# A change to a kernel

A Trainium2 kernel in Tile. Each change is traced through the code before it is run; then its result is given, and at the end why.

## The inputs

From the reference program:

~~~python
D_MODEL = 1024
BATCH = 1
SEQ = 512
DEPTH = 1
PLE_DIM = 256
NSA_HEADS = 8
NSA_GROUPS = 2
NSA_HPG = NSA_HEADS // NSA_GROUPS
HEAD_DIM = 64
CMP_LEN = 32
CMP_STRIDE = 16
CMP_HIDDEN = 256
SEL_LEN = 64
SEL_TOP = 16
WINDOW = 512
Q_BLOCK = 128
FORCE_SCORE = 1e4
CONV_CH = 512
CONV_WIDTH = 31
D_FF = 2816
FFN_CONV_WIDTH = 3
EPS = 1e-6
NEG = -1e30
NSA_Q = NSA_HEADS * HEAD_DIM
NSA_KV = 3 * 2 * NSA_GROUPS * HEAD_DIM
NSA_GATE = 3 * NSA_HEADS
CONV_IN = 2 * CONV_CH
MERGE = 2 * D_MODEL
N_IN = NSA_Q + NSA_KV + NSA_GATE + CONV_IN + MERGE
IN_SPLITS = (NSA_Q, NSA_Q + NSA_KV, NSA_Q + NSA_KV + NSA_GATE, NSA_Q + NSA_KV + NSA_GATE + CONV_IN)
DEPTH_2 = 2
N_MIXERS = 2
N_HEADS = 16
HEAD_DIM_2 = D_MODEL // N_HEADS
CONV_WIDTH_2 = 3
D_FF_2 = 4 * D_MODEL
N_ATTN = (DEPTH_2 + 1) // 2
N_CONV = DEPTH_2 // 2
RMS_EPS = 1e-6
NEG_INF = -1e30
_drawn_inputs = setup_inputs
def setup_inputs(seed=0):
    out = dict(first_inputs(seed))
    for name, value in second_inputs(seed + 1).items():
        if name != "x":
            out[name + "_2"] = value
    return out
def setup_inputs(seed=0):
    import zlib
    import numpy as np
    out = dict(_drawn_inputs(seed))
    spreads = {}
    factors = {'cmp_pos_k': 64.0,
     'cmp_pos_v': 8.0,
     'conv_b': 2.876,
     'conv_ln_b': 5.488,
     'b_conv_out': 3.117,
     'ffn_conv_b': 2.696,
     'g_ple': 5.619}
    for name, (base, spread) in spreads.items():
        noise = np.random.default_rng([zlib.crc32(name.encode()), seed]).standard_normal(out[name].shape)
        drawn = base * np.exp(spread * noise) if base else spread * noise
        out[name] = __import__('jax').numpy.asarray(drawn.astype(out[name].dtype))
    for name, factor in factors.items():
        out[name] = (out[name] * factor).astype(out[name].dtype)
    return out
~~~

## The kernel

This version passes the check below. Parts that the changes do not touch are left out, as marked.

~~~python
import math
from collections import deque
from contextlib import ExitStack, contextmanager
import numpy as np
import concourse.bacc as bacc
import concourse.bass as bass
import concourse.tile as tile
from concourse import bass_utils, mybir
from concourse._compat import with_exitstack
F32 = mybir.dt.float32
F32R = mybir.dt.float32r
I32 = mybir.dt.int32
AF = mybir.ActivationFunctionType
OP = mybir.AluOpType
PSUM = bass.MemoryType.PSUM
P = 128
T = 512
NQ = T // P
D = 1024
KD = D // P
DH = 64
HEADS = 8
HPG = 4
HEADS2 = 16
PLE = 256
CONV = 512
CW = 31
CT = CONV // P
DFF = 2816
NFF = DFF // P
DFF2 = 4096
HID = 8
NCMP = 31
CMP_HID = 256
CHUNK = 1024
LOOK = 3
EPS = 1e-6
BIG = 1e30
def _units(name, tiles, ks, group=1):
    out = []
    for i in range(0, len(tiles), group):
        for k in ks:
            for m in tiles[i : i + group]:
                out.append((name, k, m * P, P))
    return out
K8 = list(range(KD))
FIRST = 4
def weight_plan():
    p = []
    p += _units("conv_in", [0, 4, 1, 5], K8, 4)
    p += _units("kv", [0, 1], K8)
    p += _units("conv_in", [2, 6, 3, 7], K8, 1)
    p += [("cmp_k1", k, 0, CMP_HID) for k in range(16)]
    p += _units("kv", [2], K8)
    p += [("cmp_v1", k, 0, CMP_HID) for k in range(16)]
    p += _units("kv", [3], K8)
    p += [("vg", k, 0, 280) for k in K8]
    p += [("cmp_" + n + "2", k, 0, DH) for n in "kv" for k in range(2)]
    p += _units("q", [0], K8)
    for i in range(HPG):
        p += _units("ga", [2 * i], K8)
        if i + 1 < HPG:
            p += _units("q", [i + 1], K8)
        p += _units("ga", [2 * i + 1], K8)
        p += _units("gb", [i], K8)
    for m in range(KD):
        if m >= HPG:
            p += _units("gb", [m], K8)
        p += _units("nsa_out", [m], range(HPG))
    p += _units("conv_out", range(KD), range(CT))
    p += _units("w_out", range(KD), K8)
    for c0 in range(0, NFF, HID):
        js = list(range(c0, min(NFF, c0 + HID)))
        for j in js:
            p += _units("up", [j, NFF + j], K8)
        p += _units("down", range(KD), js)
    for m in range(KD):
        p += _units("ple_gate", [m], K8)
        p += _units("ple", [m], range(2))
    for layer in range(2):
        if layer == 0:
            fv = lambda g: [("fox_v", k, g * 256 + (16 if g else 0), 256 if g else 272) for k in K8]
            p += fv(0) + fv(1)
# ... lines 84 to 113 left out
def plan_chunks(plan):
    chunks, place, col, used = [], [], 0, CHUNK
    for i, (_, _, _, w) in enumerate(plan):
        if used + w > (CHUNK // 2 if len(chunks) < 3 else CHUNK):
            chunks.append([col, 0])
            used = 0
        place.append((len(chunks) - 1, used))
        used += w
        col += w
        chunks[-1][1] = used
    return chunks, place, col
VEC = {}
def _vec_layout():
    col = 0
    for name, n in (
        ("g_mix", 8), ("conv_w", CT * CW), ("conv_b", CT), ("ln_g", CT), ("ln_b", CT), ("b_co", 8),
        ("g_ffn", 8), ("fcw", 44 * 3), ("fcb", 44), ("g_ple", 8), ("g_final", 8), ("ng", 96),
        ("scw", 24), ("pos_k", 32), ("pos_v", 32), ("b_f", HEADS2),
    ):
        VEC[name] = (col, n)
        col += n
    return col
NVEC = _vec_layout()
class Line:
    def __init__(self):
        self.items = []
    def at(self, time, fn, *args):
        self.items.append((time, len(self.items), fn, args))
    def stream(self, units, t0, t1):
        total = sum(w for u in units for w, _ in u)
        done = 0
        for u in units:
            for w, fn in u:
                self.at(t0 + (t1 - t0) * done / total, fn)
                done += w
    def run(self):
        for _, _, fn, args in sorted(self.items, key=lambda i: i[:2]):
            fn(*args)
class Net:
    def __init__(self, ctx, tc, xT, pT, wall, vec, cst, out):
        self.tc, self.nc = tc, tc.nc
        self.d = dict(xT=xT, pT=pT, wall=wall, vec=vec, cst=cst, out=out)
        pool = lambda name, bufs, **kw: ctx.enter_context(tc.tile_pool(name=name, bufs=bufs, **kw))
        self.ctx = ctx
        self.const = pool("const", 1)
        self.wf = pool("wf", 2)
        self.wr = pool("wr", 3)
# ... lines 161 to 165 left out
        self.ps = pool("ps", 2, space=PSUM)
# ... lines 167 to 173 left out
    def pools(self, **bufs):
        with ExitStack() as st:
            for name, n in bufs.items():
                setattr(self, name, st.enter_context(self.tc.tile_pool(name=name, bufs=n)))
            yield
    def big(self, dt=F32R, name="b"):
        return self.pb.tile([P, T], dt, tag="b", name=name)
    def kt(self, dt=F32R, name="k", shape=None):
        return self.pk.tile(shape or [P, T], dt, tag="k", name=name)
    def et(self, dt):
        return self.pe.tile([P, T], dt, tag="e", name="e")
    def tmp(self, dt=F32, shape=None, name="t"):
        return self.pt.tile(shape or [P, T], dt, tag="t", name=name)
    def small(self, w, dt=F32, tag="s"):
        return self.ps_s.tile([P, w], dt, tag=f"{tag}{w}", name=f"s{w}", bufs=4 if tag == "e" else 2)
    def psum(self, tag=None, shape=None):
        if tag is None:
            tag = ("mm", "S", "T", "O")[self.turn % 4]
            self.turn += 1
        return self.ps.tile(shape or [P, T], F32, tag=tag, name="p" + tag)
    def v(self, name, i=0, n=1):
        c = VEC[name][0] + i
        return self.vec[:, c : c + n]
    def prep(self, j):
        if j >= len(self.chunks) or j in self.ready:
            return
        nc = self.nc
        c0, w = self.chunks[j]
        wf = self.wf.tile([P, CHUNK], F32, tag="wf", name="wf")
        nc.sync.dma_start(wf[:, :w], self.d["wall"][:, c0 : c0 + w])
        wh = self.wr.tile([P, CHUNK], F32R, tag="wh", name="wh")
        wl = self.wr.tile([P, CHUNK], F32R, tag="wl", name="wl")
        nc.scalar.activation(wh[:, :w], wf[:, :w], AF.Copy)
        nc.vector.tensor_tensor(out=wl[:, :w], in0=wf[:, :w], in1=wh[:, :w].bitcast(F32), op=OP.subtract)
        self.ready[j] = (wh, wl)
    def take(self, name, k, c0, w):
        assert self.plan[self.pos] == (name, k, c0, w), (self.plan[self.pos], (name, k, c0, w))
        j, o = self.place[self.pos]
        if o == 0:
            self.prep(j)
            self.prep(j + LOOK)
            self.ready.pop(j - 1, None)
        self.pos += 1
        wh, wl = self.ready[j]
        return wh[:, o : o + w], wl[:, o : o + w]
    def mm3(self, out, w, x, start, stop):
        mm = self.nc.tensor.matmul
        mm(out, w[0], x[0], start=start, stop=False)
        mm(out, w[1], x[0], start=False, stop=False)
        mm(out, w[0], x[1], start=False, stop=stop)
    def unit(self, name, m, xs, evac, ks=None):
        ks = ks if ks is not None else list(range(len(xs)))
        st = {}
        def piece(i, k):
            if i == 0:
                st["p"] = self.psum("mm")
            w = self.take(name, k, m * P, P)
            self.mm3(st["p"], w, xs[i], i == 0, i == len(ks) - 1)
            if i == len(ks) - 1:
                evac(st["p"])
        return [(1, lambda i=i, k=k: piece(i, k)) for i, k in enumerate(ks)]
    def gemm(self, name, tiles, xs, ks=None, tag=None):
        ks = ks if ks is not None else list(range(len(xs)))
        ps = [self.psum(tag) for _ in tiles]
        for i, k in enumerate(ks):
            for m, p in zip(tiles, ps):
                w = self.take(name, k, m * P, P)
                self.mm3(p, w, xs[i], i == 0, i == len(ks) - 1)
        return ps
    def split(self, src, h, l, scale=None):
        nc = self.nc
        if scale is None:
            nc.scalar.activation(h, src, AF.Copy)
            nc.vector.tensor_tensor(out=l, in0=src, in1=h.bitcast(F32), op=OP.subtract)
        else:
            nc.scalar.activation(h, src, AF.Copy, scale=scale)
            nc.vector.scalar_tensor_tensor(
                out=l, in0=src, scalar=scale, in1=h.bitcast(F32), op0=OP.mult, op1=OP.subtract
            )
    def split_x(self, k, g):
        h = self.px.tile([P, T], F32R, tag="x", name="xh")
        l = self.px.tile([P, T], F32R, tag="x", name="xl")
        self.split(self.h[k], h, l, g)
        return h, l
    def split_b(self, src, scale=None):
        h, l = self.big(), self.big()
        self.split(src, h, l, scale)
        return h, l
    def token_sum(self, acc, n):
        p = self.psum("T", [P, NQ])
        for q in range(NQ):
            self.nc.tensor.matmul(p[:, q : q + 1], acc[:, q * P : (q + 1) * P], self.ones[n], start=True, stop=True)
        return p
# ... lines 267 to 280 left out
    def spread(self, y, tag="T"):
        p = self.psum(tag)
        for q in range(NQ):
            self.nc.tensor.matmul(
                p[:, q * P : (q + 1) * P], y[:, q : q + 1].to_broadcast([P, P]), self.ident, start=True, stop=True
            )
        return p
    def spread_sb(self, y):
        p = self.spread(y)
        r = self.pr.tile([P, T], F32, tag="R", name="R")
        self.nc.scalar.activation(r, p, AF.Copy)
        return r
    def square_sum(self, tiles, scale=None):
        nc = self.nc
        acc = None
        for k, t in enumerate(tiles):
            s = self.tmp(name="sq")
            nc.scalar.activation(s, t, AF.Square, **({} if scale is None else {"scale": scale[k]}))
            if acc is None:
                acc = s
            else:
                nc.vector.tensor_tensor(out=acc, in0=acc, in1=s, op=OP.add)
        return acc
    def pre_norm(self, gname, i0=0):
        xs = [self.split_x(k, self.v(gname, i0 + k)) for k in range(KD)]
        return xs, *self.factors()
    def factors(self):
        r = self.rsqrt(self.token_sum(self.square_sum(self.h), D))
        return r, self.spread_sb(r)
    def fill(self, n=1):
        for _ in range(n):
            if self.fills:
                self.fills.popleft()()
    def attend(self, line, u, o, ins, first, last, gate=None):
# ... lines 315 to 317 left out
        def logits(q):
            if q == 0:
                st["p"] = self.pp.tile([P, 1280], F32, tag="P", name="P")
                st["mn"], st["sm"], st["rc"] = (self.small(NQ, tag=t) for t in ("mn", "sm", "rc"))
            qa, ka, qb, kb, _ = ins()
            w = (q + 1) * P
            s = self.psum("S")
            nc.tensor.matmul(s[:, :w], qa[:, q * P : w], ka[:, :w], start=True, stop=False)
            nc.tensor.matmul(s[:, :w], qb[:, q * P : w], kb[:, :w], start=False, stop=True)
            pq = st["p"][:, off[q] : off[q] + w]
            nc.vector.tensor_tensor_reduce(
                out=pq, in0=s[:, :w], in1=self.mask[:, T - w :], scale=1.0, scalar=BIG,
                op0=OP.add, op1=OP.min, accum_out=st["mn"][:, q : q + 1],
            )
            nc.scalar.activation(
                pq, pq, AF.Exp, bias=st["mn"][:, q : q + 1], scale=-1.0, accum_out=st["sm"][:, q : q + 1]
            )
        def norm():
            rc = st["rc"]
            nc.vector.reciprocal(rc, st["sm"])
            if gate is not None:
                nc.vector.tensor_tensor(out=rc, in0=rc, in1=gate, op=OP.mult)
            for q in range(NQ):
                pq = st["p"][:, off[q] : off[q] + (q + 1) * P]
                nc.scalar.activation(pq, pq, AF.Copy, scale=rc[:, q : q + 1])
        def turn(k):
            w = T - k * P
            t = self.psum("T")
            for q in range(k, NQ):
                nc.tensor.transpose(
                    t[:, (q - k) * P : (q - k + 1) * P], st["p"][:, off[q] + k * P : off[q] + (k + 1) * P], self.ident
                )
            ph, pl = self.tmp(F32R), self.tmp(F32R)
            nc.scalar.activation(ph[:, :w], t[:, :w], AF.Copy)
            nc.vector.tensor_tensor(out=pl[:, :w], in0=t[:, :w], in1=ph[:, :w].bitcast(F32), op=OP.subtract)
            st[k] = ph[:, :w], pl[:, :w]
        def product(k):
            ph, pl = st.pop(k)
            v = ins()[4](k)
            nc.tensor.matmul(o()[:, k * P :], v, ph, start=first and k == 0, stop=False)
            nc.tensor.matmul(o()[:, k * P :], v, pl, start=False, stop=last and k == NQ - 1)
        a, b, c = self.stages
        for i in range(NQ):
            line.at(u + i * a, logits, i)
            line.at(u + b + i * 0.25, turn, i)
            line.at(u + b + c + i * 0.25, product, i)
        line.at(u + 3 * a + 0.1, norm)
        return u + b + c + 0.76
    def evac_o(self, o, dst):
        t = self.tmp(name="ot")
        self.nc.scalar.activation(t[:DH, :], o[DH:, :], AF.Copy)
        self.nc.vector.tensor_tensor(out=dst, in0=o[:DH, :], in1=t[:DH, :], op=OP.add)
    def q_pair(self, ps, R, second):
        nc = self.nc
        t = self.tmp(name="tq")
        nc.vector.scalar_tensor_tensor(out=t, in0=ps, scalar=-(DH**-0.5), in1=R, op0=OP.mult, op1=OP.mult)
        a, b = self.kt(), self.kt()
        lo, hi = slice(0, DH), slice(DH, P)
        nc.scalar.activation(a[lo, :], t[lo, :], AF.Copy)
        nc.scalar.activation(b[hi, :], t[hi, :], AF.Copy)
        nc.vector.tensor_tensor(out=a[hi, :], in0=t[lo, :], in1=a[lo, :].bitcast(F32), op=OP.subtract)
        nc.vector.tensor_tensor(out=b[lo, :], in0=t[hi, :], in1=b[hi, :].bitcast(F32), op=OP.subtract)
        if not second:
            return a, b
        a2, b2 = self.big(), self.big()
        for t2 in (a2, b2):
            nc.gpsimd.memset(t2[DH : DH + 2, :].bitcast(F32), 1.0)
        nc.scalar.activation(a2[lo, :], t[lo, :], AF.Copy)
        nc.scalar.activation(b2[lo, :], t[hi, :], AF.Copy)
        return a, b, a2, b2
    def load(self):
        nc, d = self.nc, self.d
        one = self.small(1, tag="w")
        nc.vector.memset(one, 1.0)
        nc.scalar.activation(one, one, AF.Exp)
        self.vec = self.const.tile([P, NVEC], F32, tag="vec", name="vec")
        self.h = []
        for k in range(KD):
            t = self.const.tile([P, T], F32, tag=f"h{k}", name=f"h{k}")
            nc.sync.dma_start(t, d["xT"][k * P : (k + 1) * P, :])
            self.h.append(t)
            if k == 0:
                nc.scalar.dma_start(self.vec, d["vec"])
            if k in (0, 2, 4, 6):
                self.prep(k // 2)
        c = self.const.tile([P, NCST], F32, tag="cst", name="cst")
        nc.gpsimd.dma_start(c, d["cst"])
        self.ident = c[:, :P]
        self.mask = c[:, P : P + T]
        self.tri = c[:, P + T : 2 * P + T]
        o = 2 * P + T
        self.cmask = c[:, o : o + NQ * 32].rearrange("p (q c) -> p q c", q=NQ)
        self.cones = c[:, o + NQ * 32 : o + 2 * NQ * 32].rearrange("p (q c) -> p q c", q=NQ)
        self.ones = {}
        for n in (1, D, CONV):
            t = self.const.tile([P, 1], F32, tag=f"one{n}", name=f"one{n}")
            nc.vector.memset(t, 1.0 / n)
            self.ones[n] = t
    def conv_gate(self, i, pv, pg, R):
        nc = self.nc
        t, u = self.tmp(), self.tmp()
        nc.vector.tensor_tensor(out=t, in0=pg, in1=R, op=OP.mult)
        nc.scalar.activation(t, t, AF.Tanh, scale=0.5)
        nc.vector.scalar_tensor_tensor(out=u, in0=pv, scalar=0.5, in1=R, op0=OP.mult, op1=OP.mult)
        c = self.pv.tile([P, CW - 1 + T], F32, tag="v", name="c")
        nc.vector.memset(c[:, : CW - 1], 0.0)
        nc.vector.scalar_tensor_tensor(out=c[:, CW - 1 :], in0=t, scalar=1.0, in1=u, op0=OP.add, op1=OP.mult)
        return c
    def conv_taps(self, i, c):
        nc = self.nc
        a = self.pq.tile([P, T], F32, tag="a", name="acc", bufs=4)
        w = lambda j: self.v("conv_w", i * CW + j)
        nc.scalar.activation(a, c[:, :T], AF.Identity, scale=w(0), bias=self.v("conv_b", i))
        def tap(j):
            ins = nc.vector.scalar_tensor_tensor(
                out=a, in0=c[:, j : j + T], scalar=w(j), in1=a, op0=OP.mult, op1=OP.add
            )
            self.tc.keep_in_program_order(ins)
        for j in range(1, CW):
            self.fills.append(lambda j=j: tap(j))
        return a
    def conv_norm(self):
        nc = self.nc
        def mean_of(tiles):
            a = self.tmp()
            nc.vector.tensor_tensor(out=a, in0=tiles[0], in1=tiles[1], op=OP.add)
            for t in tiles[2:]:
                nc.vector.tensor_tensor(out=a, in0=a, in1=t, op=OP.add)
            return self.token_sum(a, CONV)
        m = self.small(NQ, tag="m")
        nc.vector.tensor_copy(m, mean_of(self.acc))
        mb = self.spread(m)
        for a in self.acc:
            nc.vector.tensor_tensor(out=a, in0=a, in1=mb, op=OP.subtract)
        r = self.spread_sb(self.rsqrt(self.token_sum(self.square_sum(self.acc), CONV)))
        ys = []
        for i, a in enumerate(self.acc):
            nc.vector.tensor_tensor(out=a, in0=a, in1=r, op=OP.mult)
            nc.scalar.activation(a, a, AF.Identity, scale=self.v("ln_g", i), bias=self.v("ln_b", i))
            t = self.tmp()
            nc.scalar.activation(t, a, AF.Tanh, scale=0.5)
            nc.vector.scalar_tensor_tensor(out=a, in0=t, scalar=1.0, in1=a, op0=OP.add, op1=OP.mult)
            if i < 3:
                y = self.pp.tile([P, 1280], F32R, tag="P", name="y")
                h, l = y[:, :T], y[:, T : 2 * T]
            else:
                h, l = self.kt(), self.kt()
            self.split(a, h, l, 0.5)
            ys.append((h, l))
        return ys
    def keys(self, ps, R):
        nc = self.nc
        t = self.tmp(name="tk")
        nc.vector.tensor_tensor(out=t, in0=ps, in1=R, op=OP.mult)
        out = []
        for g in range(2):
            own, other = slice(g * DH, (g + 1) * DH), slice((1 - g) * DH, (2 - g) * DH)
            k1, k2 = self.big(), self.big()
            nc.scalar.activation(k1[own, :], t[own, :], AF.Copy)
            nc.scalar.activation(k1[other, :], t[own, :], AF.Copy)
            nc.vector.tensor_tensor(out=k2[own, :], in0=t[own, :], in1=k1[own, :].bitcast(F32), op=OP.subtract)
            nc.vector.tensor_tensor(out=k2[other, :], in0=t[own, :], in1=k1[own, :].bitcast(F32), op=OP.subtract)
            out.append((k1, k2))
        return out
    def compress(self, n, t):
        nc = self.nc
        pos = VEC["pos_" + n][0]
        dat = self.pp.tile([P, 16 * 62], F32, tag="P", name="dat")
# ... lines 486 to 527 left out
    def gelu2(self, u, z):
        nc = self.nc
        c = math.sqrt(2.0 / math.pi)
        nc.scalar.activation(u, z, AF.Square, scale=math.sqrt(c * 0.044715))
        nc.vector.scalar_tensor_tensor(out=u, in0=u, scalar=c, in1=z, op0=OP.add, op1=OP.mult)
        nc.scalar.activation(u, u, AF.Tanh)
        nc.vector.scalar_tensor_tensor(out=u, in0=u, scalar=1.0, in1=z, op0=OP.add, op1=OP.mult)
    def compressed(self, hk, hv):
        nc = self.nc
        p = self.psum("O", [DH, 64])
        for i in range(2):
            self.mm3(p[:, :62], self.take("cmp_k2", i, 0, DH), hk[i], i == 0, i == 1)
        self.kc = []
        lo, hi = slice(0, DH), slice(DH, P)
        for g in range(2):
            k1 = self.const.tile([P, 32], F32R, tag=f"kc1{g}", name="kc1")
            k2 = self.const.tile([P, 32], F32R, tag=f"kc2{g}", name="kc2")
            nc.vector.memset(k1.bitcast(F32), 0.0)
            nc.vector.memset(k2.bitcast(F32), 0.0)
            c = slice(g * NCMP, (g + 1) * NCMP)
            src = p[:, c]
            nc.scalar.activation(k1[lo, :NCMP], src, AF.Copy)
            nc.scalar.activation(k1[hi, :NCMP], src, AF.Copy)
            for s in (lo, hi):
                nc.vector.tensor_tensor(
                    out=k2[s, :NCMP], in0=src, in1=k1[lo, :NCMP].bitcast(F32), op=OP.subtract
                )
            self.kc.append((k1, k2))
        w = [self.take("cmp_v2", i, 0, DH) for i in range(2)]
        self.vc = []
        for g in range(2):
            p = self.psum("O", [32, DH])
            c = slice(g * NCMP, (g + 1) * NCMP)
            mm = nc.tensor.matmul
            for i in range(2):
                h, l = hv[i][0][:, c], hv[i][1][:, c]
                mm(p[:NCMP, :], h, w[i][0], start=i == 0, stop=False)
                mm(p[:NCMP, :], l, w[i][0], start=False, stop=False)
                mm(p[:NCMP, :], h, w[i][1], start=False, stop=i == 1)
            z = self.const.tile([DH, P], F32R, tag=f"vc{g}", name="vc")
            nc.vector.memset(z.bitcast(F32), 0.0)
            rows = slice(g * 32, g * 32 + NCMP)
            nc.scalar.activation(z[rows, :DH], p[:NCMP, :], AF.Copy)
            t = self.tmp(name="vt")
            nc.vector.tensor_copy(t[:NCMP, :DH], z[rows, :DH].bitcast(F32))
            nc.vector.tensor_tensor(out=z[rows, DH:], in0=p[:NCMP, :], in1=t[:NCMP, :DH], op=OP.subtract)
            self.vc.append(z)
# ... lines 575 to 588 left out
                mm(p, xl[:, s], w[0], start=False, stop=False)
                mm(p, xh[:, s], w[1], start=False, stop=k == KD - 1 and q % n == n - 1)
            if k == KD - 1:
                for q, p in enumerate(st):
                    evac(q, p, r[:, q : q + 1])
        return [(2, lambda k=k: piece(k)) for k in range(KD)]
    def values(self, *args):
        for _, fn in self.values_unit(*args):
            fn()
    def split_v(self, p, r):
        nc = self.nc
        v = self.big(name="V")
        vv = v.rearrange("p (h c) -> p h c", h=4)
        src = p.rearrange("p (h c) -> p h c", h=4)
        nc.scalar.activation(vv[:, :, :DH], src, AF.Copy, scale=r)
        nc.vector.scalar_tensor_tensor(
            out=vv[:, :, DH:], in0=src, scalar=r, in1=vv[:, :, :DH].bitcast(F32), op0=OP.mult, op1=OP.subtract
        )
        return v
    def compressed_logits(self, i, qs, st):
        nc = self.nc
        s = self.psum("S", [P, NQ * 64])
        sv = s.rearrange("p (q h c) -> p q h c", q=NQ, h=2)
        for q in range(NQ):
            for g in range(2):
                for j in range(2):
                    nc.tensor.matmul(
                        sv[:, q, g, :], qs[g][:, q * P : (q + 1) * P], self.kc[g][j], start=j == 0, stop=j == 1
                    )
        e = self.tmp(name="ec")
        e = e[:, : NQ * 64]
        ev = e.rearrange("p (q h c) -> p q h c", q=NQ, h=2)
        e8 = e.rearrange("p (a c) -> p a c", c=32)
        bc = lambda m: m.unsqueeze(2).to_broadcast([P, NQ, 2, 32])
        nc.vector.tensor_tensor(out=ev, in0=sv, in1=bc(self.cmask), op=OP.add)
        mn, sm = self.small(8, tag="mn"), self.small(8, tag="sm")
        nc.vector.tensor_reduce(out=mn, in_=e8, op=OP.min, axis=mybir.AxisListType.X)
        wide = lambda m: m.unsqueeze(2).to_broadcast([P, 8, 32])
        nc.vector.tensor_tensor(out=e8, in0=e8, in1=wide(mn), op=OP.subtract)
        nc.scalar.activation(e, e, AF.Exp, scale=-1.0)
        nc.vector.tensor_reduce(out=sm, in_=e8, op=OP.add, axis=mybir.AxisListType.X)
        nc.vector.reciprocal(sm, sm)
        gates = self.gates.rearrange("p q (t g i) -> p q t g i", t=3, g=2)[:, :, 0, :, i]
        smv = sm.rearrange("p (q h) -> p q h", q=NQ)
        nc.vector.tensor_tensor(out=smv, in0=smv, in1=gates, op=OP.mult)
        nc.vector.tensor_tensor(out=e8, in0=e8, in1=wide(sm), op=OP.mult)
        nc.vector.tensor_tensor(out=ev, in0=ev, in1=bc(self.cones), op=OP.mult)
        st[i] = e
    def compressed_turn(self, i, st):
        nc = self.nc
        e = st[i]
        t = self.psum("T")
        for q in range(NQ):
            nc.tensor.transpose(t[:DH, q * P : (q + 1) * P], e[:, q * 64 : (q + 1) * 64], self.ident)
        ph, pl = self.kt(), self.kt()
        nc.scalar.activation(ph[:DH, :], t[:DH, :], AF.Copy)
        nc.vector.tensor_tensor(out=pl[:DH, :], in0=t[:DH, :], in1=ph[:DH, :].bitcast(F32), op=OP.subtract)
        st[i] = ph, pl
    def mixer(self):
        nc = self.nc
        self.load()
        xs = [self.split_x(k, self.v("g_mix", k)) for k in range(KD)]
        p0 = self.gemm("conv_in", [0, 4, 1, 5], xs)
        r, R = self.factors()
        self.acc = []
        for i in range(2):
            self.acc.append(self.conv_taps(i, self.conv_gate(i, p0[2 * i], p0[2 * i + 1], R)))
        kv = []
        for m in range(2):
            p, = self.gemm("kv", [m], xs)
            t = self.kt(F32, name="kvc")
            nc.vector.tensor_tensor(out=t, in0=p, in1=R, op=OP.mult)
            kv.append(t)
            self.fill(4)
        for i in (2, 3):
            pv, = self.gemm("conv_in", [i], xs)
            pg, = self.gemm("conv_in", [4 + i], xs)
            self.acc.append(self.conv_taps(i, self.conv_gate(i, pv, pg, R)))
            self.fill(6)
        kk, hid = [], []
        for n in range(2):
            hid.append(self.compress("kv"[n], kv[n]))
            p, = self.gemm("kv", [2 + n], xs)
            kk.append(self.keys(p, R))
            self.fill(6)
        self.gates = self.const.tile([P, NQ, 24], F32, tag="gates", name="gates")
        rh = self.small(NQ, tag="rh")
        nc.vector.tensor_scalar(rh, r, 0.5, None, op0=OP.mult)
        vs = []
        def evac(q, p, rq):
            vs.append(self.split_v(p[:, :256], rq))
            g = self.gates[:, q, :]
            nc.scalar.activation(g, p[:, 256:], AF.Tanh, scale=rh[:, q : q + 1])
            nc.vector.tensor_scalar(g, g, 0.5, 0.5, op0=OP.mult, op1=OP.add)
        self.values("vg", 0, xs, r, 280, evac, ["mm", "mm", "S", "S"])
        self.compressed(*hid)
        os, ga, gb, qs, pcs = {}, [], [], {}, {}
        def evac_q(i, p):
            qs[i] = self.q_pair(p, R, False)
        def gate(p, to, tile):
            nc.vector.tensor_tensor(out=tile, in0=p, in1=R, op=OP.mult)
            nc.scalar.activation(tile, tile, AF.Tanh, scale=0.5)
            to.append(tile)
        def evac_ga(p):
            gate(p, ga, self.big(F32, name="ga"))
        def evac_gb(p):
            while len(self.fills) > (CT - 1 - len(gb)) * (CW - 1):
                self.fill(1)
            gate(p, gb, self.pv.tile([P, CW - 1 + T], F32, tag="v", name="gb")[:, :T])
        def head(line, i, g):
            st = {}
            def o():
                if "o" not in st:
                    st["o"] = self.psum("O")
                return st["o"]
            def end():
                ph, pl = pcs[i]
                nc.tensor.matmul(o(), self.vc[g], ph[:DH, :], start=False, stop=False)
                nc.tensor.matmul(o(), self.vc[g], pl[:DH, :], start=False, stop=True)
                if g == 0:
                    os[i] = self.big(F32, name="o")
                self.evac_o(o(), os[i][g * DH : (g + 1) * DH, :])
            for t in range(2):
                k1, k2 = kk[t][g]
                vt = [v[:, (t * 2 + g) * P : (t * 2 + g + 1) * P] for v in vs]
                ins = lambda k1=k1, k2=k2, vt=vt: (qs[i][g], k1, qs[i][g], k2, lambda q: vt[q])
                gates = self.gates[:, :, (1 + t) * 8 + g * 4 + i]
                e = self.attend(line, 4 * i + 2 * g + t, o, ins, t == 0, False, gates)
            line.at(e, end)
        line = Line()
        self.stages = 0.25, 1.4, 0.45
        for _, fn in self.unit("q", 0, xs, lambda p: evac_q(0, p)):
            fn()
        units = []
        for i in range(HPG):
            units.append(self.unit("ga", 2 * i, xs, evac_ga))
            if i + 1 < HPG:
                units.append(self.unit("q", i + 1, xs, lambda p, i=i + 1: evac_q(i, p)))
            units.append(self.unit("ga", 2 * i + 1, xs, evac_ga))
            units.append(self.unit("gb", i, xs, evac_gb))
            line.at(4 * i + 0.1, lambda i=i: self.compressed_logits(i, qs[i], pcs))
            line.at(4 * i + 1.2, lambda i=i: self.compressed_turn(i, pcs))
            for g in range(2):
                head(line, i, g)
        line.stream(units, 0.0, 17.0)
        for n in range(len(self.fills)):
            line.at(n * 17.0 / len(self.fills) + 0.01, self.fill)
        line.run()
        os = [os[i] for i in range(HPG)]
        os = [self.split_b(o) for o in os]
        self.fill(len(self.fills))
        for m in range(KD):
            if m >= HPG:
                p, = self.gemm("gb", [m], xs)
                gate(p, gb, self.big(F32, name="gb"))
            p, = self.gemm("nsa_out", [m], os)
            nc.vector.scalar_tensor_tensor(out=ga[m], in0=ga[m], scalar=1.0, in1=p, op0=OP.add, op1=OP.mult)
        cs = self.conv_norm()
        us = []
        for m in range(KD):
            p, = self.gemm("conv_out", [m], cs)
            u = self.tmp()
            nc.scalar.activation(u, p, AF.Identity, bias=self.v("b_co", m))
            nc.vector.scalar_tensor_tensor(out=u, in0=gb[m], scalar=1.0, in1=u, op0=OP.add, op1=OP.mult)
            nc.vector.tensor_tensor(out=u, in0=u, in1=ga[m], op=OP.add)
            h = self.px.tile([P, T], F32R, tag="x", name="uh")
            l = self.px.tile([P, T], F32R, tag="x", name="ul")
            self.split(u, h, l, 0.5)
            us.append((h, l))
        for m in range(KD):
            p, = self.gemm("w_out", [m], us)
            nc.vector.tensor_tensor(out=self.h[m], in0=self.h[m], in1=p, op=OP.add)
    def ffn(self):
        nc = self.nc
        xs, r, R = self.pre_norm("g_ffn")
        def conv(p, j):
            v = self.pv.tile([P, CW - 1 + T], F32, tag="v", name="v")
            nc.vector.memset(v[:, :2], 0.0)
            nc.vector.tensor_tensor(out=v[:, 2 : T + 2], in0=p, in1=R, op=OP.mult)
            y = self.tmp()
            nc.scalar.activation(y, v[:, 2 : T + 2], AF.Identity, scale=self.v("fcw", 3 * j + 2), bias=self.v("fcb", j))
            for s in (1, 0):
                nc.vector.scalar_tensor_tensor(
                    out=y, in0=v[:, s : s + T], scalar=self.v("fcw", 3 * j + s), in1=y, op0=OP.mult, op1=OP.add
                )
            return y
        for c0 in range(0, NFF, HID):
            js = list(range(c0, min(NFF, c0 + HID)))
            hid = []
            for j in js:
                pg, = self.gemm("up", [j], xs)
                pv, = self.gemm("up", [NFF + j], xs)
                a, b, u = conv(pg, j), conv(pv, NFF + j), self.tmp()
                self.gelu2(u, a)
                nc.vector.tensor_tensor(out=u, in0=u, in1=b, op=OP.mult)
# ... lines 784 to 787 left out
    def load_p(self, i):
        ps = []
        for k in range(2):
            t = self.tmp(name="p")
            self.nc.gpsimd.dma_start(t, self.d["pT"][i, k * P : (k + 1) * P, :])
            h, l = self.et(F32R), self.et(F32R)
            self.split(t, h, l)
            ps.append((h, l))
        return ps
    def ple(self):
        nc = self.nc
        pp = self.load_p(0)
        xs, r, R = self.pre_norm("g_ple")
        for m in range(KD):
            pg, = self.gemm("ple_gate", [m], xs)
            pe, = self.gemm("ple", [m], pp)
            t = self.tmp()
            nc.vector.tensor_tensor(out=t, in0=pg, in1=R, op=OP.mult)
            nc.scalar.activation(t, t, AF.Tanh, scale=0.5)
            nc.vector.scalar_tensor_tensor(out=t, in0=t, scalar=1.0, in1=pe, op0=OP.add, op1=OP.mult)
            nc.vector.scalar_tensor_tensor(out=self.h[m], in0=t, scalar=0.5, in1=self.h[m], op0=OP.mult, op1=OP.add)
    def e_part(self, layer, ms):
        out = []
        for m in ms:
            p, = self.gemm(f"ple2_{layer}", [m], self.p2)
            t = self.et(F32)
            self.nc.scalar.activation(t, p, AF.Copy)
            out.append(t)
        return out
    def ng(self, layer, which, k):
        return self.v("ng", (layer * 6 + which) * 8 + k)
    def post_norm(self, m_tiles, acc, layer, which):
        nc = self.nc
        R = self.spread(self.rsqrt(self.token_sum(acc, D)), "O")
        for k in range(KD):
            nc.vector.tensor_tensor(out=m_tiles[k], in0=m_tiles[k], in1=R, op=OP.mult)
            nc.vector.tensor_tensor(out=self.h[k], in0=self.h[k], in1=m_tiles[k], op=OP.add)
    def add_square(self, acc, src, scale=1.0):
        nc = self.nc
        s = self.tmp(name="sq") if acc is not None else self.pr.tile([P, T], F32, tag="acc", name="acc", bufs=1)
        nc.scalar.activation(s, src, AF.Square, scale=scale)
        if acc is None:
            return s
        nc.vector.tensor_tensor(out=acc, in0=acc, in1=s, op=OP.add)
        return acc
    def out_product(self, name, us, layer, which, ps=()):
        nc = self.nc
        acc, ms = None, []
        for m in range(KD):
            p = ps[m] if m < len(ps) else self.gemm(name, [m], us)[0]
            acc = self.add_square(acc, p)
            t = self.big(F32, name="m")
            nc.scalar.activation(t, p, AF.Copy, scale=self.ng(layer, which, m))
            ms.append(t)
        self.post_norm(ms, acc, layer, which)
    def fox(self):
# ... lines 844 to 855 left out
        R = self.spread_sb(r)
# ... lines 857 to 862 left out
        z = self.const.tile([P, NQ, HEADS2], F32, tag="z", name="z")
        def evac(q, p, rq):
            vs.append(self.split_v(p[:, :256], rq))
            if p.shape[1] > 256:
                nc.vector.scalar_tensor_tensor(
                    out=z[:, q, :], in0=p[:, 256:], scalar=rq, in1=self.v("b_f", 0, HEADS2), op0=OP.mult, op1=OP.add
                )
        def values(g, tags):
            return self.values_unit("fox_v", g * 256 + (16 if g else 0), xs, r, 256 if g else 272, evac, tags)
# ... lines 872 to 888 left out
        ch = self.pv.tile([HEADS2, CW - 1 + T], F32R, tag="v", name="ch")[:, :T]
        cl = self.pv.tile([HEADS2, CW - 1 + T], F32R, tag="v", name="cl")[:, :T]
# ... lines 891 to 893 left out
        def evac_q(i, p):
            qs[i] = self.q_pair(p, R, True)
        def evac_k(i, p):
            t = self.tmp(name="tk")
            nc.vector.tensor_tensor(out=t, in0=p, in1=R, op=OP.mult)
            ka, kb, ka2, kb2 = self.kt(), self.kt(), self.big(), self.big()
            for own, other, k1, k2, hd in ((lo, hi, ka, ka2, 2 * i), (hi, lo, kb, kb2, 2 * i + 1)):
                nc.scalar.activation(k1[own, :], t[own, :], AF.Copy)
                nc.scalar.activation(k1[other, :], t[own, :], AF.Copy)
                nc.vector.tensor_tensor(out=k2[lo, :], in0=t[own, :], in1=k1[own, :].bitcast(F32), op=OP.subtract)
                nc.gpsimd.dma_start(k2[DH : DH + 1, :], ch[hd : hd + 1, :])
                nc.gpsimd.dma_start(k2[DH + 1 : DH + 2, :], cl[hd : hd + 1, :])
            ks[i] = ka, kb, ka2, kb2
        def pair(i):
            return [
                self.unit("fox_q", i, xs, lambda p: evac_q(i, p)),
                self.unit("fox_k", i, xs, lambda p: evac_k(i, p)),
            ]
        def head(line, hd):
            i, s = hd // 2, hd % 2
            st = {}
            def ins():
                v = lambda q: vs[(hd // 4) * 4 + q][:, (hd % 4) * P : (hd % 4 + 1) * P]
                return qs[i][s], ks[i][s], qs[i][2 + s][: DH + 2, :], ks[i][2 + s][: DH + 2, :], v
            def o():
                if "o" not in st:
                    st["o"] = self.psum("O")
                return st["o"]
            def end():
                if s == 0:
                    os[i] = self.big(F32, name="o")
                self.evac_o(st["o"], os[i][s * DH : (s + 1) * DH, :])
            def ready():
                h = self.px.tile([P, T], F32R, tag="x", name="oh")
                l = self.px.tile([P, T], F32R, tag="x", name="ol")
                self.split(os.pop(i), h, l)
                us[i] = h, l
            e = self.attend(line, hd, o, ins, True, True)
            line.at(e, end)
            if s == 1:
                line.at(max(e + 0.01, 13.45 + 0.1 * i), ready)
        def out_piece(k):
            if not outs:
                outs.extend(self.psum("mm") for _ in range(2))
            for m in range(2):
                self.mm3(outs[m], self.take("fox_out", k, m * P, P), us[k], k == 0, k == KD - 1)
        line = Line()
        self.stages = 0.25, 1.4, 0.45
        for _, fn in sum(pair(0), []):
            fn()
        for hd in range(HEADS2):
            head(line, hd)
        units = []
        for i in range(1, KD):
            if i == 6:
                units.append(values(2, ["mm", "mm"]))
            units += pair(i)
        units.append(values(3, ["mm", "mm"]))
        line.stream(units, 0.0, 13.4)
        for k in range(KD):
            line.at(max(14.0 + 0.3 * k, 2 * k + 3.9), out_piece, k)
        line.run()
        self.out_product("fox_out", us, 0, 1, outs)
    def short_conv(self):
        nc = self.nc
        xs, r, R = self.next_norm(1, 0)
        R2 = self.pv.tile([P, CW - 1 + T], F32, tag="v", name="R2")[:, :T]
        nc.vector.tensor_tensor(out=R2, in0=R, in1=R, op=OP.mult)
        us = []
        for i in range(KD):
            if i == 0:
                pb, pc, pu = self.gemm("sc_in", [0, 8, 16], xs)
            else:
                pb, = self.gemm("sc_in", [i], xs)
                pc, = self.gemm("sc_in", [8 + i], xs)
                pu, = self.gemm("sc_in", [16 + i], xs)
            b, c, y = self.tmp(), self.tmp(), self.tmp()
            nc.vector.tensor_tensor(out=b, in0=pb, in1=R, op=OP.mult)
            nc.vector.tensor_tensor(out=c, in0=pc, in1=R2, op=OP.mult)
            z = self.pv.tile([P, CW - 1 + T], F32, tag="v", name="z")
            nc.vector.memset(z[:, :2], 0.0)
            nc.vector.tensor_tensor(out=z[:, 2 : T + 2], in0=pu, in1=c, op=OP.mult)
            w = lambda s: self.v("scw", 3 * i + s)
            nc.scalar.activation(y, z[:, 2 : T + 2], AF.Copy, scale=w(2))
            for s in (1, 0):
                nc.vector.scalar_tensor_tensor(
                    out=y, in0=z[:, s : s + T], scalar=w(s), in1=y, op0=OP.mult, op1=OP.add
                )
            nc.vector.tensor_tensor(out=y, in0=y, in1=b, op=OP.mult)
            us.append(self.split_b(y))
        self.out_product("sc_out", us, 1, 1)
    def next_norm(self, layer, which):
        xs = [self.split_x(k, self.ng(layer, which, k)) for k in range(KD)]
        r = self.rsqrt(self.token_sum(self.square_sum(self.h), D))
        return xs, r, self.spread_sb(r)
    def mlp(self, layer, xs, r, R):
        nc = self.nc
        acc, ms = None, []
        nch = DFF2 // (HID * P)
        for c in range(nch):
            js = list(range(c * HID, (c + 1) * HID))
            groups = [js[:FIRST]] + [[j] for j in js[FIRST:]] if c == 0 else [[j] for j in js]
            hid = []
            for grp in groups:
                for p in self.gemm(f"up2_{layer}", grp, xs):
                    t, u = self.tmp(), self.tmp()
                    nc.vector.tensor_tensor(out=t, in0=p, in1=R, op=OP.mult)
                    nc.vector.scalar_tensor_tensor(out=u, in0=t, scalar=0.0, in1=t, op0=OP.max, op1=OP.mult)
                    hid.append(self.split_b(u))
            for m in range(KD):
                p, = self.gemm(f"down2_{layer}", [m], hid, js)
                if c == 0:
                    t = self.big(F32, name="m")
                    nc.scalar.activation(t, p, AF.Copy)
                    ms.append(t)
                else:
                    nc.vector.tensor_tensor(out=ms[m], in0=ms[m], in1=p, op=OP.add)
                if c == nch - 1:
                    acc = self.add_square(acc, ms[m])
                    nc.scalar.activation(ms[m], ms[m], AF.Copy, scale=self.ng(layer, 3, m))
        self.post_norm(ms, acc, layer, 3)
    def gate2(self, layer, xs, r, R, es):
        nc = self.nc
        acc, ms, m = None, [], 0
        for grp in [list(range(FIRST))] + [[j] for j in range(FIRST, KD)]:
            for p in self.gemm(f"gate2_{layer}", grp, xs):
                t = self.tmp()
                nc.vector.tensor_tensor(out=t, in0=p, in1=R, op=OP.mult)
                nc.scalar.activation(t, t, AF.Tanh, scale=0.5)
                b = self.big(F32, name="m")
                nc.vector.scalar_tensor_tensor(out=b, in0=t, scalar=1.0, in1=es[m], op0=OP.add, op1=OP.mult)
                acc = self.add_square(acc, b, 0.5)
                nc.vector.tensor_scalar(b, b, self.ng(layer, 5, m), 0.5, op0=OP.mult, op1=OP.mult)
                ms.append(b)
                m += 1
        self.post_norm(ms, acc, layer, 5)
    def run(self, stop=99):
        steps = [
            (self.mixer, dict(pp=3, pv=4, pq=1, pk=8)), (self.ffn, dict(pv=4)), (self.ple, dict(pe=4)),
            (self.fox, dict(pp=3, pv=2, pk=12)), (self.tail, dict(pe=12)),
        ]
        for s, pools in steps:
            with self.pools(**pools):
                s()
        for k in range(KD):
            self.nc.sync.dma_start(self.d["out"][k * P : (k + 1) * P, :], self.h[k])
    def tail(self):
        self.mlp0()
        with self.pools(pv=4):
            self.short_conv()
        self.mlp1()
    def mlp0(self):
        self.p2 = self.load_p(1)
        es = self.e_part(0, range(0, 4))
        self.mlp(0, *self.next_norm(0, 2))
        es += self.e_part(0, range(4, 8))
        self.gate2(0, *self.next_norm(0, 4), es)
        self.p2 = self.load_p(2)
        self.es = self.e_part(1, range(0, 3))
    def mlp1(self):
        self.es += self.e_part(1, range(3, 6))
        self.mlp(1, *self.next_norm(1, 2))
        self.es += self.e_part(1, range(6, 8))
        self.gate2(1, *self.next_norm(1, 4), self.es)
NCST = 2 * P + T + 2 * NQ * 32
@with_exitstack
def tile_two_blocks(ctx: ExitStack, tc: tile.TileContext, xT, pT, wall, vec, cst, out, stop=99):
    Net(ctx, tc, xT, pT, wall, vec, cst, out).run(stop)
def _constants():
    c = np.zeros((P, NCST), np.float32)
    i = np.arange(P)
    c[:, :P] = np.eye(P)
    c[:, P : P + T][:, T - P :] = np.where(i[None, :] > i[:, None], BIG, 0.0)
    c[:, P + T : 2 * P + T] = i[:, None] <= i[None, :]
    o = 2 * P + T
    t = np.arange(NQ)[None, :, None] * P + i[:, None, None]
    b = np.arange(32)[None, None, :]
    ok = (16 * b + 31 <= t) & (b < NCMP)
    c[:, o : o + NQ * 32] = np.where(ok, 0.0, BIG).reshape(P, -1)
    c[:, o + NQ * 32 :] = ok.reshape(P, -1)
    return c
def _pack(a):
    a = {k: np.asarray(v) for k, v in a.items()}
    w_in = a["w_in"][0]
    order = [g * HPG + i for i in range(HPG) for g in range(2)]
    heads = (np.array(order)[:, None] * DH + np.arange(DH)[None, :]).ravel()
    kv = w_in[:, 512:1280].reshape(D, 6, 128)
    fox = a["w_attn_in_2"][0]
    fv = fox[:, 2048:3072]
    sc = a["w_conv_in_2"][0]
    mats = {
        "conv_in": w_in[:, 1304:2328],
        "kv": np.concatenate([kv[:, 0], kv[:, 1], kv[:, 2], kv[:, 4]], 1),
        "vg": np.concatenate([kv[:, 3], kv[:, 5], w_in[:, 1280:1304]], 1),
        "q": w_in[:, :512][:, heads],
        "ga": w_in[:, 2328:3352],
        "gb": w_in[:, 3352:4376],
        "cmp_k1": a["w_cmp_k1"][0], "cmp_k2": a["w_cmp_k2"][0],
        "cmp_v1": a["w_cmp_v1"][0], "cmp_v2": a["w_cmp_v2"][0],
        "conv_out": a["w_conv_out"][0],
        "nsa_out": a["w_o_nsa"][0][heads],
        "w_out": a["w_out"][0],
        "up": a["w_up"][0], "down": a["w_down"][0],
        "ple_gate": a["w_ple_gate"][0], "ple": a["w_ple"][0],
        "fox_v": np.concatenate([fv[:, :256], fox[:, 3072:], fv[:, 256:]], 1),
        "fox_q": fox[:, :1024], "fox_k": fox[:, 1024:2048],
        "fox_out": a["w_attn_out_2"][0],
        "sc_in": sc, "sc_out": a["w_conv_out_2"][0],
    }
    for i in range(2):
        mats[f"up2_{i}"] = a["w_mlp_up_2"][i]
        mats[f"down2_{i}"] = a["w_mlp_down_2"][i]
        mats[f"gate2_{i}"] = a["w_ple_gate_2"][i]
        mats[f"ple2_{i}"] = a["w_ple_proj_2"][i]
    plan = weight_plan()
    wall = np.empty((P, sum(w for *_, w in plan)), np.float32)
    col = 0
    for name, k, c, w in plan:
        wall[:, col : col + w] = mats[name][k * P : (k + 1) * P, c : c + w]
        col += w
    vec = np.zeros((P, NVEC), np.float32)
    def put(name, v):
        c, n = VEC[name]
        vec[:, c : c + n] = v
    cols = lambda v: np.asarray(v).reshape(-1, P).T
    taps = lambda w: w.T.reshape(-1, P, w.shape[0]).transpose(1, 0, 2).reshape(P, -1)
    put("g_mix", cols(a["g_mix"][0]))
    put("conv_w", taps(a["conv_w"][0]))
# ... lines 1122 to 1129 left out
    put("g_final", cols(a["g_final"]))
    put("ng", cols(a["norm_g_2"].reshape(-1)))
    put("scw", taps(a["conv_w_2"][0]))
    for n in ("k", "v"):
        pos = a["cmp_pos_" + n][0].reshape(16, 2, DH).transpose(2, 1, 0).reshape(DH, 32)
        put("pos_" + n, np.concatenate([pos, pos], 0))
    put("b_f", np.broadcast_to(a["b_forget_2"][0], (P, HEADS2)))
    pT = np.stack([a["p"][0, 0].T, a["p_2"][0, 0].T, a["p_2"][1, 0].T])
    return {
        "xT": np.ascontiguousarray(a["x"][0].T), "pT": np.ascontiguousarray(pT),
        "wall": wall, "vec": vec, "cst": _constants(),
    }
def kernel(**inputs):
    arrays = _pack(inputs)
    nc = bacc.Bacc("TRN2", target_bir_lowering=False, num_devices=1)
    args = {
        n: nc.dram_tensor(n, list(v.shape), F32, kind="ExternalInput").ap() for n, v in arrays.items()
    }
    out = nc.dram_tensor("out", [D, T], F32, kind="ExternalOutput").ap()
    with tile.TileContext(nc) as tc:
        tile_two_blocks(tc, **args, out=out)
    r = bass_utils.run_bass_kernel_spmd(nc, [arrays], core_ids=[0])
    return np.ascontiguousarray(r.results[0]["out"].T)[None]
~~~

## The check

Each version is built for the chip and then run in the instruction-level simulator with its race detector on. The run must end, and the outputs must be finite and agree with the reference within bounds. A version can fail by a data race, a semaphore race, a deadlock, NaN or inf, wrong values, a read of memory that it has not written, or a refusal by the build. The simulator fills memory that was never written with NaN and refuses most reads of bytes that still belong to an earlier tile. Tile gives a tile its slot at its first write; tiles of one tag take their slots in the order in which the code first writes them, while other ready work may be reordered; a deadlock over slots is found when the kernel is built. The race detector takes semaphore waits and drains, with what follows from them, as order. Queue order serves between TensorE's matmuls and transposes, except in the row-tile case below; on another engine it does not order a compute instruction's write after an earlier compute instruction's read, whatever the distance. It also counts as data races, when nothing orders them, two engines on one PSUM bank and 32-partition quadrant, reads included; two matmuls from different row tiles of one tiling mode into one bank and quadrant; and two Pool instructions in which different Q7 cores both read or both write the same 16 partitions, the cores being counted from each operand's start partition. A wait on an engine's compute instruction covers its earlier compute instructions. Most reads of SBUF or PSUM bytes last written under another tensor's name are refused, padding included.

## Change 1, to the kernel above

~~~diff
--- before.py
+++ after.py
@@ -432,7 +432,7 @@
             ins = nc.vector.scalar_tensor_tensor(
                 out=a, in0=c[:, j : j + T], scalar=w(j), in1=a, op0=OP.mult, op1=OP.add
             )
-            self.tc.keep_in_program_order(ins)
+            pass
         for j in range(1, CW):
             self.fills.append(lambda j=j: tap(j))
         return a
@@ -733,7 +733,8 @@
         line.stream(units, 0.0, 17.0)
         for n in range(len(self.fills)):
             line.at(n * 17.0 / len(self.fills) + 0.01, self.fill)
-        line.run()
+        with self.tc.manual_schedule():
+            line.run()
         os = [os[i] for i in range(HPG)]
         os = [self.split_b(o) for o in os]
         self.fill(len(self.fills))
@@ -952,7 +953,8 @@
         line.stream(units, 0.0, 13.4)
         for k in range(KD):
             line.at(max(14.0 + 0.3 * k, 2 * k + 3.9), out_piece, k)
-        line.run()
+        with self.tc.manual_schedule():
+            line.run()
         self.out_product("fox_out", us, 0, 1, outs)
     def short_conv(self):
         nc = self.nc
~~~

### Trace

1. Hunks in order.
   - `tap` loses `keep_in_program_order(ins)`; it touches the `a` accumulators and the `v` tiles.
   - The mixer's `line.run()` goes under `manual_schedule()`: tags mm, S, T, O, P, k, t, b, v, wf, wh, wl.
   - fox's `line.run()` goes under the same context with the same tags. No shape, index or operand changes.

2. Taps. Can they run out of order or race? Each has `in1=a` and `out=a`, so tap j reads what tap j-1 wrote; the dependency remains and Tile emits the waits. The removed call constrained only the schedule. Values hold.

3. Does the v tag (`pv=4`) survive program order in the mixer line? Four `c` tiles fill it. `evac_gb` drains fills to (3-len(gb))*30 first: at most 90 left for gb 0, 0 left for gb 3. The fills are FIFO, so c_i's last tap is emitted before gb_i's first write. Closed by that `while`.

4. PSUM, two slots per tag. O: head (i,g) opens at u0+1.85 and ends at u0+3.61; the next opens at u0+3.85. S and T are written and evacuated inside one call. mm units are sequential. These hold in written order.

5. P (`pp=3`): logits(0) at u, last read turn(3) at u+2.15. At u+2 the tiles u, u+1, u+2 are live, and u+3 comes after the release. Three suffice. k (`pk=8`): q1 evacuates at piece 15, 15*17/120 = 2.125, while qs[0] lives to 3.75 and pcs[0] from 1.2: six tiles. At 5.2 to 5.61, qs[1] plus two pcs pairs: six. Fits. The sizes behind t and b are in left-out lines.

6. Weights: `self.wr = pool("wr", 3)` and `LOOK = 3`. At a chunk's first piece, `take` runs `self.prep(j)`, then `self.prep(j + LOOK)`, before any matmul on chunk j. Live then: j, j+1, j+2. The write of wh[j+3] on ScalarE and of wl[j+3] on VectorE need chunk j's slots, whose last readers are matmuls written later. Does something else on ScalarE or VectorE stand between?

7. Chunk positions. Columns before vg: 4096+2048+4096+4096+1024+4096+1024 = 20480. Minus the 3*512 of the first chunks, 18944 = 18.5 chunks, so vg starts at 512. One vg piece gives 792; three reach 840; three more reach 840; the last gives 280; four cmp pieces of 64 give 536; q0 k=0..2 reach 920. A new chunk holds q0 k=3..7 and ga0 k=0..2. The next, called j, starts at stream piece 3 (time 0.425) and ends with piece 10 (time 1.417).

8. The line around j, u=0. At 0.425, ScalarE receives `activation(wh...)` for j+3, which awaits piece 10 on TensorE. After it on ScalarE come the Exps of logits(2) at 0.5 and logits(3) at 0.75, then norm at 0.85. TensorE receives turn(0) at 1.4, whose transposes read `st["p"]` after norm, ahead of piece 10 at 1.417. In program order: wh[j+3] waits for piece 10, piece 10 sits behind turn(0), turn(0) waits for norm, and norm sits behind wh[j+3]. The Trainium skill states strict FIFO for ScalarE and VectorE, and matmuls starting and completing in program order on TensorE. That is a cycle.

9. Why did the kernel run before? The scheduler could let ready Exps, norm and copies pass the blocked prep. The removed `keep_in_program_order` concerned taps only. Does the new context remove that freedom? Its body is not printed; its name and placement around a timed, sorted line indicate written order.

10. Middle trip: the chunk of pieces 11..18 starts at 1.558 and ends at 2.55. turn(1)'s ScalarE copy at 1.65 follows that prep, and product(1) at 2.10 precedes piece 18. The same cycle recurs. fox uses the same `take` with attention interleaved; its exact chunk offset rests on left-out plan lines. There is no need for it, since the mixer comes first.

11. Weighing: dependencies, PSUM, P, k and v tags hold. The weight pool needs four chunks live in written order and has three, with attention work between the blocked write and its release. The forecast is a slot deadlock, found at build in the mixer's line. The remaining doubt is whether the context fixes order strictly.

Verdict before the run: it deadlocks (chance of passing: 10 in 100).

### Result

The version deadlocked.

~~~text
DeadlockException: Deadlock detected!
Tile wh_1192 (needed by I-1194, InstActivation from kernel.py::206) is waiting for a slot of tag 'wh' (without tag= or offset=, a tile's tag is its name) of pool 'wr' (bufs=3); all of that tag's slots are held by wh_1009, wh_1112, wh_967.
Tile wf_1395 (needed by I-1396, InstDMACopy from kernel.py::203) is waiting for a slot of tag 'wf' (without tag= or offset=, a tile's tag is its name) of pool 'wf' (bufs=2); all of that tag's slots are held by wf_1190, wf_1274.
Tile pS_1224 (needed by I-1225, InstMatmult from kernel.py::325) is waiting for a slot of tag 'S' of pool 'ps' (bufs=2); all of that tag's slots are held by pS_1200, pS_1212.
If the tiles on a line above must be live at the same time, raise bufs= for their tag or give some of them another tag.
  line 1151, in kernel: with tile.TileContext(nc) as tc:
~~~

## Trying a fix

Steps 6 and 8 found this. `wh_1192` is their chunk-ahead write; `wh_967`, `wh_1009` and `wh_1112` hold all three slots of tag `wh`. `pS_1224` and `wf_1395` likely queue behind it. A prefetch fitting three slots is needed; lowering `LOOK` needs no extra space.

~~~diff
--- before.py
+++ after.py
@@ -34,5 +34,5 @@
 CMP_HID = 256
 CHUNK = 1024
-LOOK = 3
+LOOK = 2
 EPS = 1e-6
 BIG = 1e30
~~~

With `LOOK = 2`, chunk j's first piece prepares j+2 in the slot of j-1, whose matmuls are all written earlier; `wf` likewise reuses chunk j's buffer after its split. No tile grows. `load` still prepares four chunks, but outside the manual sections, as in the passing kernel. The risk is a second slot cycle that this one hid, chiefly in tags t or b, whose pool sizes are left out; the printed line times suggest they fit. Chance of passing: 77 in 100.

The patched version passed the check.

The run confirms that a one-chunk-shorter prefetch breaks the slot cycle with both manual sections kept; it was not run on a chip. The patch cures the fault, giving up one chunk of lookahead throughout. The first try endorses step 8, whose closing link was wrong. The forecast's "suggest they fit" guessed at left-out pool sizes. Its "is needed" says too much: the message also offers a larger `bufs=`, which was not tried. `load` still prepares four chunks for three slots; manual order spread there would need that mended.

## Why change 1 failed

In a fixed written order, a prefetch that waits for a slot holds up what is written after it on its engine, so nothing that the slot's remaining readers need may stand there. `take` calls `prep` before chunk j's matmuls.

Here the cycle closes through VectorE: the `wl` subtract reads the blocked `wh`, and the `tensor_tensor_reduce` calls of logits(1) and logits(2) stand behind it. Both S slots stay held, so logits(3) at 0.75 stops TensorE before pieces 6 to 8, the last of chunk j.

Before the change, the scheduler could pass a blocked prep with ready work.

On a chip. The build stops while the instructions are being ordered, so no program exists and nothing reaches a chip.

The trace in hindsight. Step 6 decided it, and step 9 named the lost freedom. The cause is right, but the closing link is wrong.

Step 1, fox's line "with the same tags": its `ready` also writes tag x from `self.px`, its printed calls write no tag v, and the list leaves out the tags of `small`, which both lines use; this did not decide the result.

Step 7, "3*512 of the first chunks": two chunks stop at 512, so vg starts at 0 and chunk j at piece 1, not "piece 3 (time 0.425)".

Step 8, "turn(0) at 1.4 ... ahead of piece 10": j ends with piece 8 at 1.133, before turn(0). The link is tag S through VectorE, which step 4 closed for written order alone.

Step 10, "pieces 11..18 starts at 1.558 and ends at 2.55": it is pieces 9..16, 1.275 to 2.267.

Step 9 guessed at the context's unprinted body. The deadlock makes strict order likely, and the patched version's pass agrees with it.

To carry over. When a software-pipelined stream is put under a fixed schedule, check whether each prefetch that needs a slot of a chunk still in use stands ahead, on its engine, of evacuations or other work that the chunk's remaining matmuls need, and recount chunk boundaries from the packing loop.
